# A change to a kernel

A Trainium2 kernel in raw Bass. Each change is traced through the code before it is run; then its result is given, and at the end why.

## The inputs

From the reference program:

~~~python
D_MODEL = 1024
BATCH = 1
SEQ = 128
DEPTH = 2
DEC_BATCH = 1
DEC_SEQ = 256
PAST_LEN = 128
GRID_W = 64
D_MIX = D_MODEL
ATTN_WIDTH = D_MIX // 2
POOL_WIDTH = D_MIX - ATTN_WIDTH
HEAD_DIM = 64
N_HEADS = ATTN_WIDTH // HEAD_DIM
N_KV_HEADS = 2
KV_WIDTH = N_KV_HEADS * HEAD_DIM
POOL_WINDOWS = (2, 4, 8, 16)
N_POOL_GROUPS = len(POOL_WINDOWS)
POOL_GC = POOL_WIDTH // N_POOL_GROUPS
IN_COLS = ATTN_WIDTH + 2 * KV_WIDTH + POOL_WIDTH
D_FF = 2816
N_EXPERTS = 8
TOP_K = 2
D_FF_EXPERT = 2816
N_DENSE = (DEPTH + 1) // 2
N_MOE = DEPTH // 2
Q_BLOCK = 128
ROPE_THETA = 10000.0
EPS = 1e-6
kernel_name = "hybrid_pool_gqa_prefix_diffusion_step"
_drawn_inputs = setup_inputs
def setup_inputs(seed: int = 0) -> dict:
    key = jax.random.key(seed)
    ks = jax.random.split(key, 32)
    f32 = jnp.float32
    def nrm(k, shape, scale=1.0):
        return jax.random.normal(k, shape, f32) * scale
    D = D_MODEL
    return {
        "x_prompt": nrm(ks[0], (BATCH, SEQ, D)),
        "x_sample": nrm(ks[1], (DEC_BATCH, DEC_SEQ, D)),
        "cache_k": nrm(ks[2], (DEC_BATCH, DEPTH, PAST_LEN, N_KV_HEADS, HEAD_DIM)),
        "cache_v": nrm(ks[3], (DEC_BATCH, DEPTH, PAST_LEN, N_KV_HEADS, HEAD_DIM)),
        "c": nrm(ks[4], (DEC_BATCH, D)),
        "c_ctx": nrm(ks[5], (D,)),
        "norm1_w": 1.0 + nrm(ks[6], (DEPTH, D), 0.05),
        "norm2_w": 1.0 + nrm(ks[7], (DEPTH, D), 0.05),
        "ada_w": nrm(ks[8], (DEPTH, D, 6 * D), 0.5 * D ** -0.5),
        "ada_b": nrm(ks[9], (DEPTH, 6 * D), 0.02),
        "w_in": nrm(ks[10], (DEPTH, D, IN_COLS), D ** -0.5),
        "w_o": nrm(ks[11], (DEPTH, D_MIX, D), D_MIX ** -0.5),
        "q_norm_w": 1.0 + nrm(ks[12], (DEPTH, HEAD_DIM), 0.05),
        "k_norm_w": 1.0 + nrm(ks[13], (DEPTH, HEAD_DIM), 0.05),
        "pool_w": nrm(ks[14], (DEPTH, N_POOL_GROUPS, POOL_GC, POOL_GC), POOL_GC ** -0.5),
        "pool_scale": 1.0 + nrm(ks[15], (DEPTH, POOL_WIDTH), 0.1),
        "ffn_w1": nrm(ks[16], (N_DENSE, D, D_FF), D ** -0.5),
        "ffn_w3": nrm(ks[17], (N_DENSE, D, D_FF), D ** -0.5),
        "ffn_w2": nrm(ks[18], (N_DENSE, D_FF, D), D_FF ** -0.5),
        "router_w": nrm(ks[19], (N_MOE, D, N_EXPERTS), D ** -0.5),
        "router_b": nrm(ks[20], (N_MOE, N_EXPERTS), 0.01),
        "moe_w1": nrm(ks[21], (N_MOE, N_EXPERTS, D, D_FF_EXPERT), D ** -0.5),
        "moe_w3": nrm(ks[22], (N_MOE, N_EXPERTS, D, D_FF_EXPERT), D ** -0.5),
        "moe_w2": nrm(ks[23], (N_MOE, N_EXPERTS, D_FF_EXPERT, D), D_FF_EXPERT ** -0.5),
    }
def setup_inputs(seed=0):
    import zlib
    import numpy as np
    out = dict(_drawn_inputs(seed))
    spreads = {}
    factors = {'cache_k': 3.165, 'cache_v': 3.021, 'q_norm_w': 8.0, 'router_b': 22.444}
    for name, (base, spread) in spreads.items():
        noise = np.random.default_rng([zlib.crc32(name.encode()), seed]).standard_normal(out[name].shape)
        drawn = base * np.exp(spread * noise) if base else spread * noise
        out[name] = __import__('jax').numpy.asarray(drawn.astype(out[name].dtype))
    for name, factor in factors.items():
        out[name] = (out[name] * factor).astype(out[name].dtype)
    return out
~~~

## The kernel

This version passes the check below. Parts that the changes do not touch are left out, as marked.

~~~python
import concourse.bass as bass
from concourse import mybir
from contextlib import ExitStack
import numpy as np
P = 128
D = 1024
KD = D // P
DEPTH = 2
N_PROMPT, N_SAMPLE, PAST = 128, 256, 128
N = N_PROMPT + N_SAMPLE
NT = N // P
HD = 64
N_HEADS, N_KV = 8, 2
ATTN = N_HEADS * HD
KV_W = N_KV * HD
POOL_W = D - ATTN
WINDOWS = (2, 4, 8, 16)
NG = len(WINDOWS)
IN_COLS = ATTN + 2 * KV_W + POOL_W
FF = 2816
NF = FF // P
NE = 8
GRID_W = 64
THETA = 10000.0
EPS = 1e-6
SLOTS = 6
SPLIT = 3
UCOLS = 256
UNIT = KD * UCOLS
MODS = 6 * KD
ADA_UNITS = 6 * D // UCOLS
MIX_UNITS = 6 + D // UCOLS
GROUPS = NF // 2
FF_UNITS = 3 * GROUPS
ITEM = 6
NQ = ATTN // P
NQK = NQ + N_KV
PAD = max(WINDOWS) // 2
PADW = PAD + N_PROMPT + PAD + N_SAMPLE + PAD
SEQS = ((0, N_PROMPT), (N_PROMPT, N))
PADDED = (PAD, 2 * PAD + N_PROMPT)
UNITS = [(t, h) for t in range(NT) for h in range(N_HEADS)]
NU = len(UNITS)
C_ID, C_ONE, C_BLK, C_PERM, C_TRI = 0, P, 2 * P, 3 * P, 4 * P
C_IOTA = 5 * P
C_RANK = C_IOTA + N
C_SEL = C_RANK + NE
N_CONST = C_SEL + 2
M_COS, M_SIN, M_INV = 0, N_SAMPLE, 2 * N_SAMPLE
N_MTAB = M_INV + NG * N
# ... lines 51 to 79 left out
def build(nc, x_prompt, x_sample, cache_k, cache_v, c, c_ctx, norm1_w, norm2_w, ada_w, ada_b,
# ... lines 81 to 86 left out
    ALU = mybir.AluOpType
    ACT = mybir.ActivationFunctionType
    AX = mybir.AxisListType
    ds = bass.ds
    ctx = ExitStack()
    with ctx:
        def sb(name, shape, dt=f32):
            return ctx.enter_context(nc.sbuf_tensor(name, shape, dt))
        def sem(name):
            return ctx.enter_context(nc.semaphore(name))
        ring = sb("ring", [P, SLOTS, UNIT])
        w_hi = sb("w_hi", [P, SPLIT, UNIT], f32r)
        w_lo = sb("w_lo", [P, SPLIT, UNIT], f32r)
# ... lines 100 to 120 left out
        def part(t, at, *dims):
            n = int(np.prod(dims))
            v = t[:, at:at + n]
            if len(dims) == 2:
                return v.rearrange("p (a b) -> p a b", a=dims[0])
            if len(dims) == 3:
                return v.rearrange("p (a b c) -> p a b c", a=dims[0], b=dims[1])
            return v
# ... lines 129 to 156 left out
        mtab = part(tables, 0, N_MTAB)
        pw = part(tables, N_MTAB, DEPTH * NG, P)
        bank = [ctx.enter_context(nc.psum_tensor(f"bank{i}", [P, 512], f32)) for i in range(8)]
        ident = const[:, C_ID:C_ID + P]
# ... lines 161 to 167 left out
        R_CTX, R_C, R_PS, R_QN, R_KN, R_END = 0, KD, 2 * KD, 2 * KD + DEPTH * NG, 2 * KD + DEPTH * NG + 2, 2 * KD + DEPTH * NG + 4
        def adab(l):
            return cols[:, 0, l * MODS:(l + 1) * MODS]
        def normw(n):
            a = DEPTH * MODS + (n % 2) * DEPTH * KD + (n // 2) * KD
            return cols[:, 0, a:a + KD]
        slot_full = [sem(f"slot_full{s}") for s in range(SLOTS)]
        A0 = [0, ADA_UNITS + MIX_UNITS + FF_UNITS]
        M0 = [a + ADA_UNITS for a in A0]
        F0 = [m + MIX_UNITS for m in M0]
        def slot(i):
            return ring[:, i % SLOTS, :]
        def block(i):
            return slot(i).rearrange("p (k n) -> p k n", k=KD)
        def loads(i):
            def n(u):
                for l in range(DEPTH):
                    if u == M0[l] + 2:
                        return 4
                    if u >= F0[l] and (l == 1 or u < F0[0] + FF_UNITS):
                        return 2 if (u - F0[l]) % 3 < 2 else 1
                return 1
            return sum(n(u) for u in range(i % SLOTS, i + 1, SLOTS))
        def wait_unit(eng, i, turns=0):
            if isinstance(turns, int):
                eng.wait_ge(slot_full[i % SLOTS], 16 * loads(i))
            else:
                per_turn = loads(i + 2 * FF_UNITS) - loads(i)
                eng.wait_ge(slot_full[i % SLOTS], turns * (16 * per_turn) + 16 * (loads(i) - per_turn))
        def order(i):
            return i - ADA_UNITS * (1 if i < A0[1] else 2)
        def split_count(sems, i, turns=0):
            n = order(i) // SPLIT + 1
            per_turn = 2 * FF_UNITS // SPLIT
            return sems[order(i) % SPLIT], n if isinstance(turns, int) else turns * per_turn + (n - per_turn)
        def hi_of(i):
            return w_hi[:, order(i) % SPLIT, :]
        def lo_of(i):
            return w_lo[:, order(i) % SPLIT, :]
        s_x, s_const, s_mtab, s_rows, s_pw, s_cache, s_router = map(
            sem, ("x_in", "const_in", "mtab_in", "rows_in", "pw_in", "cache_in", "router_in"))
        s_xt, s_xa, s_xv = sem("x_transposed"), sem("x_kept_act"), sem("x_kept_dve")
        s_colsT, s_cols, s_cond = sem("cols_transposed"), sem("cols_kept"), sem("cond_silu")
        s_pad = sem("pads_zeroed")
        s_dve, s_act, s_pool = sem("dve_step"), sem("act_step"), sem("pool_step")
        per = lambda name, n=DEPTH: [sem(f"{name}{i}") for i in range(n)]
        s_ada, s_mod, s_apk, s_apm = per("ada_done"), per("mod_ready"), per("ada_kept"), per("ada_summed")
        s_c0 = sem("cond_zeroed")
        s_hi, s_lo = per("weights_hi", SPLIT), per("weights_lo", SPLIT)
        s_naf, s_nhi = sem("norm_affine"), sem("norm_hi")
        s_nsq, s_nss, s_nvar, s_nstd, s_nt, s_nh = map(sem, (
# ... lines 219 to 232 left out
        S = {n: sem(f"ff_{n}") for n in ("first", "up", "silu", "mul", "tr", "g_hi", "g_lo", "down",
                                          "y_act", "y_dve", "back", "x_add")}
        def item(part, g, s, ns):
            return part * (ITEM * GROUPS) + ITEM * g + (s + 1) * (ITEM // ns)
# ... lines 237 to 243 left out
        N_ROW_LOADS, N_CACHE_LOADS = 10, 3 * DEPTH
        def by_count(eng, e, body, none=False):
# ... lines 246 to 248 left out
            with eng.Else():
                with eng.If(n <= 2 * P):
                    body(2)
                with eng.Else():
                    if not none:
                        body(3)
                    else:
                        with eng.If(n <= N):
                            body(3)
                        with eng.Else():
                            body(0)
        def gather_banks(ns):
            return (0, 2, 3) if ns < 3 else (0,)
        blockctx = ctx.enter_context(nc.Block())
        @blockctx.sync
        def _(sp):
            def free(i):
                u = i - SLOTS
                if u < 0:
                    return
                for l in range(DEPTH):
                    if A0[l] <= u < M0[l]:
                        sp.wait_ge(s_ada[l], u - A0[l] + 1)
                        return
                sp.wait_ge(*split_count(s_lo, u))
            def columns(i, w, a, n=UCOLS):
                free(i)
                sp.dma_start(block(i)[:, :, 0:n],
                             w[:, a:a + n].rearrange("(k p) n -> p k n", p=P)).then_inc(slot_full[i % SLOTS], 16)
            def ff_unit(i, j, w1, w3, w2):
                g, kind = j // 3, j % 3
                full = slot_full[i % SLOTS]
                if kind < 2:
                    dst = slot(i).rearrange("p (k m n) -> p k m n", k=KD // 2, m=2)
                    r = kind * (D // 2)
                    for m, w in enumerate((w1, w3)):
                        sp.dma_start(dst[:, :, m, :], w[r:r + D // 2, g * UCOLS:(g + 1) * UCOLS].rearrange(
                            "(k p) n -> p k n", p=P)).then_inc(full, 16)
                else:
                    sp.dma_start(slot(i).rearrange("p (f n) -> p f n", f=2),
                                 w2[g * 2 * P:(g + 1) * 2 * P, :].rearrange("(f p) n -> p f n", p=P)).then_inc(full, 16)
            for l in range(DEPTH):
                for u in range(ADA_UNITS):
                    columns(A0[l] + u, ada_w[l], u * UCOLS)
                m = M0[l]
                columns(m, w_in[l], 0)
                columns(m + 1, w_in[l], UCOLS)
                free(m + 2)
                dst = block(m + 2).rearrange("p k (g r n) -> p k g r n", g=N_KV, r=2)
                for g in range(N_KV):
                    src = w_in[l][:, ATTN + g * HD:ATTN + (g + 1) * HD].rearrange("(k p) n -> p k n", p=P)
                    for r in range(2):
                        sp.dma_start(dst[:, :, g, r, :], src).then_inc(slot_full[(m + 2) % SLOTS], 16)
                columns(m + 3, w_in[l], ATTN + 2 * KV_W)
                columns(m + 4, w_in[l], ATTN + 2 * KV_W + UCOLS)
                columns(m + 5, w_in[l], ATTN + KV_W, KV_W)
                for u in range(D // UCOLS):
                    columns(m + 6 + u, w_o[l], u * UCOLS)
                if l == 0:
                    for j in range(FF_UNITS):
                        free(F0[0] + j)
                        ff_unit(F0[0] + j, j, ffn_w1[0], ffn_w3[0], ffn_w2[0])
            with sp.Fori(1, NE // 2 + 1) as turn:
                for q in range(2):
                    w1, w3, w2 = (w[0, ds(2 * turn - 2 + q, 1)].rearrange("o k n -> (o k) n")
                                  for w in (moe_w1, moe_w3, moe_w2))
                    for j in range(FF_UNITS):
                        i = F0[1] + q * FF_UNITS + j
                        sp.wait_ge(*split_count(s_lo, i - SLOTS, turn))
                        ff_unit(i, j, w1, w3, w2)
            sp.wait_ge(s_ya, NT)
            sp.wait_ge(s_yv, NT)
            sp.dma_start(y_prompt[0], y_sb[:, 0, :]).then_inc(s_out, 16)
            sp.dma_start(y_sample[0].rearrange("(t p) d -> p t d", p=P), y_sb[:, 1:NT, :]).then_inc(s_out, 16)
            sp.wait_ge(s_out, 32)
            for l in range(DEPTH):
                sp.wait_ge(s_kv[l], 32)
        @blockctx.tensor
        def _(pe):
# ... lines 328 to 339 left out
            def three(out, a_hi_, a_lo_, b_hi_, b_lo_, first, last):
                mm(out, a_hi_, b_hi_, start=first, stop=False)
                mm(out, a_hi_, b_lo_, start=False, stop=False)
                return mm(out, a_lo_, b_hi_, start=False, stop=last)
            def wait_split(i, turns=0):
                pe.wait_ge(*split_count(s_lo, i, turns))
            def split_block(t, i):
                return t(i).rearrange("p (k n) -> p k n", k=KD)
            def ada(l):
# ... lines 349 to 354 left out
                for u in range(ADA_UNITS + 1):
                    if u < ADA_UNITS:
                        wait_unit(pe, A0[l] + u)
                        if u >= 2:
                            pe.wait_ge(s_apk[l], u - 1)
# ... lines 360 to 372 left out
            def norm(n):
                for k in range(KD):
                    pe.wait_ge(s_nsq, n * KD + k + 1)
                    last = mm(bank[0][:, 0:N], ones, hf[:, k, :], start=(k == 0), stop=(k == KD - 1))
                last.then_inc(s_nss, 1)
            def projections(l):
                m = M0[l]
                nchunk = NQK + NG + 1
                for j in range(nchunk + 3):
                    if j < nchunk:
                        u = m + j // 2
                        if j % 2 == 0:
                            wait_split(u)
                        wh, wl = split_block(hi_of, u), split_block(lo_of, u)
                        if 3 <= j < NQK + 3:
                            pe.wait_ge(s_sq[l], j - 2)
                        elif j >= NQK + 3:
                            pe.wait_ge(s_u[l], j - 2 - NQK)
                        n = slice(j % 2 * P, (j % 2 + 1) * P)
                        for k in range(KD):
                            if j == 0:
                                pe.wait_ge(s_nh, 2 * l * KD + k + 1)
                            last = three(bank[j % 3][:, 0:N], wh[:, k, n], wl[:, k, n], a_hi[:, k, :], a_lo[:, k, :],
                                         k == 0, k == KD - 1)
                        last.then_inc(s_proj[l], 1)
                    i = j - 1
                    if 0 <= i < NQK:
                        pe.wait_ge(s_sq[l], i + 1)
                        if i >= 2:
                            pe.wait_ge(s_var[l], i - 1)
                        mm(bank[3 + i % 2][:, 0:N], blocks, sq[:, i % 3, :], start=True, stop=True).then_inc(s_ss[l], 1)
                    i = j - 3
                    if 0 <= i < NQK:
                        pe.wait_ge(s_qn[l], i + 1)
                        if i >= 2:
                            pe.wait_ge(s_qk[l], i - 1)
                        mm(bank[5 + i % 2][:, 0:N_SAMPLE], perm, qn[:, i, N_PROMPT:N],
                           start=True, stop=True).then_inc(s_rot[l], 1)
                pe.wait_ge(s_vT[l], 1)
                for t in range(NT):
                    last = tr(bank[0][:, t * KV_W:(t + 1) * KV_W], vT[:, t * P:(t + 1) * P], ident)
                last.then_inc(s_vn[l], 1)
                pe.wait_ge(s_var[l], NQK)
                for g in range(N_KV):
                    last = tr(bank[3][:, g * P:(g + 1) * P], qn[:, NQ + g, 0:N_PROMPT], ident)
                last.then_inc(s_kt[l], 1)
                pe.wait_ge(s_cache, 16 * N_CACHE_LOADS)
                for g in range(N_KV):
                    last = tr(bank[4][:, g * P:(g + 1) * P], kc_nat[:, l, g * P:(g + 1) * P], ident)
                last.then_inc(s_kct[l], 1)
            def pooling(l):
                pe.wait_ge(s_pw, 16)
                for g in range(NG):
                    pe.wait_ge(s_d[l], g + 1)
                    if g == 0:
                        pe.wait_ge(s_av[l], NU // 2)
                    if g >= 2:
                        pe.wait_ge(s_pooled[l], g - 1)
                    mm(bank[g % 2][:, 0:N], pw[:, l * NG + g, :], diff[:, g, :],
                       start=True, stop=True).then_inc(s_pool_mm[l], 1)
            def attention(l):
# ... lines 434 to 437 left out
                for s in range(NU + 3):
# ... lines 439 to 463 left out
                    if 0 <= i < NU:
# ... lines 465 to 469 left out
                        b = bank[5 + i // 2 % 2]
                        vs = [v_new[:, 0, :]] if t == 0 else [v_new[:, 1, :], v_new[:, 2, :], vc[:, l, :]]
                        for kt, v in enumerate(vs):
                            last = mm(b[a:a + HD, 0:P], v[:, g * HD:(g + 1) * HD],
# ... lines 474 to 476 left out
            def output(l):
                pe.wait_ge(s_pooled[l], NG)
                for d in range(KD):
                    i = M0[l] + 6 + d // 2
                    if d % 2 == 0:
                        wait_split(i)
                    if d >= 4:
                        pe.wait_ge(s_x1[l], d - 3)
                    wh, wl = split_block(hi_of, i), split_block(lo_of, i)
                    n = slice(d % 2 * P, (d % 2 + 1) * P)
                    for k in range(KD):
                        last = three(bank[2 + d % 4][:, 0:N], wh[:, k, n], wl[:, k, n], a_hi[:, k, :], a_lo[:, k, :],
                                     k == 0, k == KD - 1)
                    last.then_inc(s_wo[l], 1)
            def feed_forward(part, F, turns, ns):
                def down(g, s):
                    B = F + 3 * g + 2
                    if s == 0:
                        wait_split(B, turns)
                    pe.wait_ge(S["g_lo"], item(part, g, s, ns))
                    wh, wl = (t(B).rearrange("p (f n) -> p f n", f=2) for t in (hi_of, lo_of))
                    for f in range(2):
                        for a_, w_ in ((g_hi, wh), (g_hi, wl), (g_lo, wh)):
                            for half in range(2):
                                first = g == 0 and f == 0 and a_ is g_hi and w_ is wh
                                final = g == GROUPS - 1 and f == 1 and a_ is g_lo
                                last = mm(bank[6 - 2 * s + half][:, :], a_[:, f, :],
                                          w_[:, f, half * 512:(half + 1) * 512], start=first, stop=final)
                    last.then_inc(S["down"], ITEM // ns)
                before = None
                for g in range(GROUPS):
                    for s in range(ns):
                        for k in range(KD):
                            U = F + 3 * g + k // 4
                            if s == 0 and k % 4 == 0:
                                wait_split(U, turns)
                            wh, wl = (t(U).rearrange("p (k n) -> p k n", k=KD // 2)[:, k % 4, :]
                                      for t in (hi_of, lo_of))
                            tile = slice(s * P, (s + 1) * P)
                            last = three(bank[0][:, :], a_hi[:, k, tile], a_lo[:, k, tile], wh, wl,
                                         k == 0, k == KD - 1)
                            if k == 3 and s == ns - 1:
                                last.then_inc(S["first"], 1)
                        last.then_inc(S["up"], ITEM // ns)
                        if before:
                            down(*before)
                        pe.wait_ge(S["mul"], item(part, g, s, ns))
                        for f in range(2):
                            last = tr(bank[1][:, f * P:(f + 1) * P], g_nat[:, f * P:(f + 1) * P], ident)
                        last.then_inc(S["tr"], ITEM // ns)
                        before = (g, s)
                return lambda: down(*before)
            def dense():
                feed_forward(0, F0[0], 0, NT)()
                pe.wait_ge(S["y_act"], 1)
                pe.wait_ge(S["y_dve"], 1)
                for d in range(KD):
                    if d >= 4:
                        pe.wait_ge(S["x_add"], d - 3)
                    for t in range(NT):
                        last = tr(bank[4 + d % 4][:, t * P:(t + 1) * P], y_sb[:, t, d * P:(d + 1) * P], ident)
                    last.then_inc(S["back"], 1)
# ... lines 539 to 583 left out
            def scatter(e, ns, odd):
                pe.wait_ge(S["y_act"], e + 2)
                pe.wait_ge(S["y_dve"], e + 2)
                for d in range(KD):
                    if d >= 4:
                        pe.wait_ge(S["x_add"], e * KD + KD + d - 3)
                    for s in range(ns):
                        last = mm(bank[4 + d % 4][:, 0:N], y_sb[:, s, d * P:(d + 1) * P],
                                  gatedT[odd][:, s, :], start=(s == 0), stop=(s == ns - 1))
                    last.then_inc(S["back"], 1)
# ... lines 594 to 609 left out
            by_count(pe, slice(0, 1), lambda ns: gather(0, ns, gather_banks(1), 0))
            def expert(turn, q, ns):
                e = 2 * turn - 2 + q
                pe.wait_ge(s_gtk, e * ITEM + ITEM)
                last_down = feed_forward(e + 1, F0[1] + q * FF_UNITS, turn, ns)
                def then(ns_next):
                    if ns_next:
                        gather(e + 1, ns_next, gather_banks(ns), 1 - q)
                    last_down()
                    scatter(e, ns, q)
                by_count(pe, e + 1, then, none=True)
# ... lines 621 to 630 left out
        def _(act):
            A = nc.scalar.activation
            steps = [0]
            def step(ins):
                steps[0] += 1
                ins.then_inc(s_act, 1)
                act.wait_ge(s_act, steps[0])
# ... lines 638 to 653 left out
            kcv = kc_nat.rearrange("p l (g r n) -> p l g r n", g=N_KV, r=2)
            for l in range(DEPTH):
                for r in range(2):
                    act.dma_start(kcv[:, l, :, r, :], cache_k[0, l]).then_inc(s_cache, 16)
# ... lines 658 to 660 left out
            for k in range(0, KD, 2):
                act.wait_ge(s_xt, k + 1)
                A(xT[:, k, :], bank[k][:, 0:N], ACT.Copy).then_inc(s_xa, 1)
            act.wait_ge(s_cols, 2)
            act.wait_ge(s_c0, 1)
            A(cond32[:, :, 0], cols[:, 1, R_CTX:R_CTX + KD], ACT.Silu)
            A(cond32[:, :, 1], cols[:, 1, R_C:R_C + KD], ACT.Silu).then_inc(s_cond, 1)
            def ada(l):
                for u in range(ADA_UNITS):
                    act.wait_ge(s_ada[l], u + 1)
                    if u >= 2:
                        act.wait_ge(s_apm[l], u - 1)
                    A(ada_part[:, u % 2, :], bank[4 + u % 2][:, 0:UCOLS], ACT.Copy).then_inc(s_apk[l], 1)
            def hi(i, freed, turns=0):
                wait_unit(act, i, turns)
                if freed:
                    act.wait_ge(*freed)
                A(hi_of(i), slot(i), ACT.Copy).then_inc(s_hi[order(i) % SPLIT], 1)
            def mix_hi(l, u):
                def used(l, v):
                    if v < 0:
                        return (S["first"], GROUPS) if v == -3 else ((S["up"], S["down"])[v + 2], ITEM * GROUPS)
                    return (s_proj[l], min(2 * v + 2, NQK + NG + 1)) if v < 6 else (s_wo[l], 2 * (v - 6) + 2)
                hi(M0[l] + u, used(l, u - 3) if u >= 3 or l == 1 else None)
            def norm(n):
                for k in range(KD):
                    if n == 0:
# ... lines 688 to 690 left out
                    elif n % 2 == 1:
                        act.wait_ge(s_x1[n // 2], k + 1)
                    else:
                        act.wait_ge(S["x_add"], k + 1)
                    A(hf[:, k, :], xT[:, k, :], ACT.Square).then_inc(s_nsq, 1)
                act.wait_ge(s_nvar, n + 1)
                A(rstd[:], rstd[:], ACT.Sqrt).then_inc(s_nstd, 1)
                sh = 0 if n % 2 == 0 else 3 * KD
                for k in range(KD + 1):
                    if k < KD:
# ... lines 701 to 705 left out
                    if k >= 1 and n < 3:
                        act.wait_ge(s_naf, n * KD + k)
                        A(a_hi[:, k - 1, :], hf[:, k - 1, :], ACT.Copy).then_inc(s_nhi, 1)
            def projections(l):
                for u in range(2):
                    mix_hi(l, u + 1)
                for j in range(NQK + 1):
                    if j < NQK:
                        act.wait_ge(s_proj[l], j + 1)
                        if j >= 3:
                            act.wait_ge(s_qn[l], j - 2)
                            act.wait_ge(s_ss[l], j - 2)
                        A(raw[:, j % 3, :], bank[j % 3][:, 0:N], ACT.Copy).then_inc(s_raw[l], 1)
                        A(sq[:, j % 3, :], bank[j % 3][:, 0:N], ACT.Square).then_inc(s_sq[l], 1)
                    if j >= 1:
                        act.wait_ge(s_var[l], j)
                        A(hr[:, (j - 1) % 2, :], hr[:, (j - 1) % 2, :], ACT.Sqrt).then_inc(s_std[l], 1)
                    if j in (1, 3, 5):
                        mix_hi(l, 3 + j // 2)
                act.wait_ge(s_pad, 1)
                for g in range(NG):
                    act.wait_ge(s_proj[l], NQK + g + 1)
                    for (a, b), at in zip(SEQS, PADDED):
                        last = A(upad[:, g, at:at + b - a], bank[(NQK + g) % 3][:, a:b], ACT.Copy)
                    last.then_inc(s_u[l], 1)
                act.wait_ge(s_proj[l], NQK + NG + 1)
                A(vT, bank[(NQK + NG) % 3][:, 0:N], ACT.Copy).then_inc(s_vT[l], 1)
                act.wait_ge(s_vn[l], 1)
                A(v_new, bank[0][:, 0:NT * KV_W].rearrange("p (t n) -> p t n", t=NT), ACT.Copy).then_inc(s_v[l], 1)
                act.wait_ge(s_kct[l], 1)
                A(kcT, bank[4][:, 0:N_KV * PAST].rearrange("p (g n) -> p g n", g=N_KV), ACT.Copy).then_inc(s_kck[l], 1)
                act.wait_ge(s_v[l], 1)
                act.dma_start(new_v[0, l].rearrange("s g n -> s (g n)"), v_new[:, 0, :]).then_inc(s_kv[l], 16)
                act.wait_ge(s_kn[l], 1)
                act.dma_start(new_k[0, l], k_nat[:, :, 0:HD]).then_inc(s_kv[l], 16)
                for u in range(3):
                    mix_hi(l, 6 + u)
            def attention(l):
                for s in range(NU + 4):
# ... lines 745 to 752 left out
                    if 0 <= i < NU:
                        n = N_PROMPT if UNITS[i][0] == 0 else N_SAMPLE + PAST
                        act.wait_ge(s_pt[l], i + 1)
                        if i >= 2:
                            act.wait_ge(s_pv[l], i - 1)
                        A(probsT[:, i % 2, 0:n], bank[3 + i % 2][:, 0:n], ACT.Copy).then_inc(s_ptk[l], 1)
                    i = s - 4
                    if i >= 0 and i % 2 == 1:
                        t, h = UNITS[i]
                        act.wait_ge(s_pv[l], i + 1)
                        A(a_hi[:, h // 2, t * P:(t + 1) * P], bank[5 + i // 2 % 2][:, 0:P], ACT.Copy
                          ).then_inc(s_ah[l], 1)
            def pooling(l):
                for g in range(NG):
                    act.wait_ge(s_pool_mm[l], g + 1)
                    A(a_hi[:, NQ + g, :], bank[g % 2][:, 0:N], ACT.Copy,
                      scale=cols[:, 1, R_PS + l * NG + g:R_PS + l * NG + g + 1]).then_inc(s_pool_hi[l], 1)
            def group_hi(part, F, turns, g, kind):
                if kind < 2:
                    freed = (S["first"], part * GROUPS + g) if kind == 0 else (S["up"], item(part, g, -1, 1))
                else:
                    freed = (S["down"], item(part, g, -1, 1))
                if isinstance(part, int) and g == 0:
                    freed = (s_wo[0], (4, 6, 8)[kind])
                hi(F + 3 * g + kind, freed, turns)
            def feed_forward(part, F, turns, ns, late=False):
                n = ITEM // ns
                for g in range(GROUPS):
                    for s in range(ns):
                        if s == ns - 1 and g + 1 < GROUPS:
                            group_hi(part, F, turns, g + 1, 0)
                        act.wait_ge(S["up"], item(part, g, s, ns))
                        A(silu_h, bank[0][:, 0:UCOLS], ACT.Silu).then_inc(S["silu"], n)
                        if s == ns - 1 and g + 1 < GROUPS:
                            group_hi(part, F, turns, g + 1, 1)
                        if s == 0 and not (late and g == GROUPS - 1):
                            group_hi(part, F, turns, g, 2)
                        act.wait_ge(S["tr"], item(part, g, s, ns))
                        A(g_hi[:], bank[1][:, 0:UCOLS].rearrange("p (f n) -> p f n", f=2), ACT.Copy
                          ).then_inc(S["g_hi"], n)
            def keep_y(part, ns):
                act.wait_ge(S["down"], item(part, GROUPS - 1, ns - 1, ns))
                for s in range(ns):
                    last = A(y_sb[:, s, 0:512], bank[6 - 2 * s][:, :], ACT.Copy)
                last.then_inc(S["y_act"], 1)
            for l in range(DEPTH):
                ada(l)
                mix_hi(l, 0)
# ... lines 801 to 814 left out
            for t in range(NT):
                act.wait_ge(s_hnt, 2 * t + 1)
                A(h_nat[:, t, 0:512], bank[2 * (t % 2)][:, :], ACT.Copy).then_inc(s_hna, 1)
            act.wait_ge(s_dl, 1)
            A(rsmall[:, 3, :], rsmall[:, 2, :], ACT.Exp).then_inc(s_ed, 1)
            act.wait_ge(s_route, 1)
            act.wait_ge(s_wo[1], KD)
            def gathered(e, ns, banks, odd, middle):
                for k in range(KD):
                    if k == KD // 2:
                        middle()
                    act.wait_ge(s_gd, e * KD + k + 1)
                    A(a_hi[:, k, 0:ns * P], bank[banks[k % len(banks)]][:, 0:ns * P], ACT.Copy).then_inc(s_ga, 1)
                for s in range(ns):
                    act.wait_ge(s_gt, e * ITEM + (s + 1) * (ITEM // ns))
                    A(gatedT[odd][:, s, :], bank[banks[s % len(banks)]][:, 0:N], ACT.Copy
                      ).then_inc(s_gtk, ITEM // ns)
# ... lines 832 to 834 left out
            def expert(turn, q, ns):
                e = 2 * turn - 2 + q
                F = F0[1] + q * FF_UNITS
                feed_forward(e + 1, F, turn, ns, late=(ns == 1))
                def then(ns_next):
                    def last_unit():
                        if ns == 1:
                            group_hi(e + 1, F, turn, GROUPS - 1, 2)
                    if ns_next:
                        gathered(e + 1, ns_next, gather_banks(ns), 1 - q, last_unit)
                    else:
                        last_unit()
                    keep_y(e + 1, ns)
                    if ns_next:
                        group_hi(e + 2, F + FF_UNITS, turn, 0, 0)
                        group_hi(e + 2, F + FF_UNITS, turn, 0, 1)
# ... lines 851 to 854 left out
            for t in range(NT):
                act.wait_ge(s_yt, 2 * t + 1)
                A(y_sb[:, t, 0:512], bank[2 * t][:, :], ACT.Copy).then_inc(s_ya, 1)
        @blockctx.gpsimd
        def _(pool):
            steps = [0]
            def step(ins):
                steps[0] += 1
                ins.then_inc(s_pool, 1)
                pool.wait_ge(s_pool, steps[0])
# ... lines 865 to 899 left out
        def _(dve):
            V = nc.vector
            steps = [0]
            def step(ins):
                steps[0] += 1
                ins.then_inc(s_dve, 1)
                dve.wait_ge(s_dve, steps[0])
# ... lines 907 to 913 left out
            def modulation(l):
                dve.wait_ge(s_apm[l], ADA_UNITS)
                step(V.tensor_tensor(mod[:, l, :, :], bank[3][:, 0:2 * MODS].rearrange("p (m c) -> p m c", c=2),
                                     adab(l).unsqueeze(2).to_broadcast((P, MODS, 2)), ALU.add))
                for i in range(2):
                    sc = (1 + 3 * i) * KD
                    last = V.scalar_tensor_tensor(scale_n[:, 2 * l + i], mod[:, l, sc:sc + KD, :], 1.0,
                                                  normw(2 * l + i).unsqueeze(2).to_broadcast((P, KD, 2)),
                                                  ALU.add, ALU.mult)
                last.then_inc(s_mod[l], 1)
                dve.wait_ge(s_mod[l], 1)
            def norm(n):
                dve.wait_ge(s_nss, n + 1)
                V.tensor_scalar(rstd[:], bank[0][:, 0:N], 1.0 / D, EPS, ALU.mult, ALU.add).then_inc(s_nvar, 1)
                dve.wait_ge(s_nstd, n + 1)
                step(V.reciprocal(rstd[:], rstd[:]))
                for k in range(KD):
                    V.tensor_tensor(hf[:, k, :], xT[:, k, :], rstd[:], ALU.mult).then_inc(s_nt, 1)
                if n < 3:
                    for k in range(KD):
                        dve.wait_ge(s_nhi, n * KD + k + 1)
                        V.tensor_tensor(a_lo[:, k, :], hf[:, k, :], a_hi[:, k, :].bitcast(f32), ALU.subtract
                                        ).then_inc(s_nh, 1)
            def lo(i, turns=0):
                dve.wait_ge(*split_count(s_hi, i, turns))
                V.tensor_tensor(lo_of(i), slot(i), hi_of(i).bitcast(f32), ALU.subtract
                                ).then_inc(s_lo[order(i) % SPLIT], 1)
            def projections(l):
                dve.wait_ge(s_mtab, 16)
                for u in range(2):
                    lo(M0[l] + u + 1)
                for j in range(NQK + 2):
                    if j < NQK:
                        dve.wait_ge(s_ss[l], j + 1)
                        if j >= 2:
                            dve.wait_ge(s_qn[l], j - 1)
                        V.tensor_scalar(hr[:, j % 2, :], bank[3 + j % 2][:, 0:N], 1.0 / HD, EPS,
                                        ALU.mult, ALU.add).then_inc(s_var[l], 1)
                    i = j - 1
                    if 0 <= i < NQK:
                        dve.wait_ge(s_std[l], i + 1)
                        step(V.reciprocal(hr[:, i % 2, :], hr[:, i % 2, :]))
                        dve.wait_ge(s_raw[l], i + 1)
                        w = (R_QN if i < NQ else R_KN) + l
                        V.scalar_tensor_tensor(qn[:, i, :], raw[:, i % 3, :], cols[:, 1, w:w + 1], hr[:, i % 2, :],
                                               ALU.mult, ALU.mult).then_inc(s_qn[l], 1)
                    if j in (2, 4, 6):
                        lo(M0[l] + 2 + j // 2)
                    i = j - 2
                    if 0 <= i < NQK:
                        dve.wait_ge(s_rot[l], i + 1)
                        step(V.tensor_tensor(rope_b[:, i % 2, :], bank[5 + i % 2][:, 0:N_SAMPLE],
                                             mtab[:, M_SIN:M_SIN + N_SAMPLE], ALU.mult))
                        dve.wait_ge(s_ra[l], i + 1)
                        V.tensor_tensor(qn[:, i, N_PROMPT:N], rope_a[:, i % 2, :], rope_b[:, i % 2, :],
                                        ALU.add).then_inc(s_qk[l], 1)
                dve.wait_ge(s_kt[l], 1)
                V.tensor_copy(k_nat[:], bank[3][:, 0:N_KV * P].rearrange("p (g n) -> p g n", g=N_KV)
                              ).then_inc(s_kn[l], 1)
                for u in range(3):
                    lo(M0[l] + 6 + u)
# ... lines 975 to 997 left out
            def pooling(l):
                for g in range(NG):
                    dve.wait_ge(s_pool_hi[l], g + 1)
                    w = R_PS + l * NG + g
                    V.scalar_tensor_tensor(a_lo[:, NQ + g, :], bank[g % 2][:, 0:N], cols[:, 1, w:w + 1],
                                           a_hi[:, NQ + g, :].bitcast(f32), ALU.mult, ALU.subtract
                                           ).then_inc(s_pooled[l], 1)
            def add_x(src, ready, first, g, l, done, chunks=range(KD)):
                for d in chunks:
                    dve.wait_ge(ready, first + d + 1)
                    for q, (a, b) in enumerate(SEQS):
                        last = V.scalar_tensor_tensor(xT[:, d, a:b], src(d)[:, a:b], mod[:, l, g + d, q:q + 1],
                                                      xT[:, d, a:b], ALU.mult, ALU.add)
                    last.then_inc(done, 1)
            def feed_forward(part, F, turns, ns, late=False, halfway=None):
                n = ITEM // ns
                for g in range(GROUPS):
                    if g == GROUPS // 2 and halfway:
                        halfway()
                    for s in range(ns):
                        if s == ns - 1 and g + 1 < GROUPS:
                            lo(F + 3 * (g + 1), turns)
                        dve.wait_ge(S["silu"], item(part, g, s, ns))
                        V.tensor_tensor(g_nat, silu_h, bank[0][:, UCOLS:2 * UCOLS], ALU.mult).then_inc(S["mul"], n)
                        if s == ns - 1 and g + 1 < GROUPS:
                            lo(F + 3 * (g + 1) + 1, turns)
                        if s == 0 and not (late and g == GROUPS - 1):
                            lo(F + 3 * g + 2, turns)
                        dve.wait_ge(S["g_hi"], item(part, g, s, ns))
                        V.tensor_tensor(g_lo[:], bank[1][:, 0:UCOLS].rearrange("p (f n) -> p f n", f=2),
                                        g_hi[:].bitcast(f32), ALU.subtract).then_inc(S["g_lo"], n)
            def keep_y(part, ns):
                dve.wait_ge(S["down"], item(part, GROUPS - 1, ns - 1, ns))
                for s in range(ns):
                    last = V.tensor_copy(y_sb[:, s, 512:D], bank[7 - 2 * s][:, :])
                last.then_inc(S["y_dve"], 1)
            def routing():
# ... lines 1035 to 1044 left out
                def first_largest(x, largest, out):
                    step(V.reduce_max(largest, x, AX.X))
                    step(V.tensor_tensor(eq, x, wide(largest), ALU.is_equal))
                    step(V.tensor_tensor(key, eq, rk, ALU.mult))
                    step(V.reduce_max(m(5), key, AX.X))
                    step(V.tensor_tensor(out, key, wide(m(5)), ALU.is_equal))
# ... lines 1051 to 1072 left out
            def one_hot(e, now):
                V.tensor_copy(cur[:].rearrange("p (o i t) -> p o i t", o=1, i=2), route[:, now, :, :]
                              ).then_inc(s_cur, 1)
                dve.wait_ge(s_cur, e + 1)
                for t in range(NT):
                    V.tensor_scalar(onehot[:, t, :], iota, cur[:, t:t + 1], None, ALU.is_equal)
                for t in range(NT):
                    last = V.tensor_scalar(gated[:, t, :], iota, cur[:, t:t + 1],
                                           cur[:, NT + t:NT + t + 1], ALU.is_equal, ALU.mult)
                last.then_inc(s_oh, 1)
            def gathered(e, ns, banks, middle):
                for k in range(KD):
                    if k == KD // 2:
                        middle()
                    dve.wait_ge(s_ga, e * KD + k + 1)
                    V.tensor_tensor(a_lo[:, k, 0:ns * P], bank[banks[k % len(banks)]][:, 0:ns * P],
                                    a_hi[:, k, 0:ns * P].bitcast(f32), ALU.subtract).then_inc(s_gv, 1)
            def expert(turn, q, ns):
                e = 2 * turn - 2 + q
                F = F0[1] + q * FF_UNITS
                def next_one_hot():
                    dve.wait_ge(s_gt, e * ITEM + ITEM)
                    one_hot(e + 1, ds(e + 1, 1))
                feed_forward(e + 1, F, turn, ns, late=(ns == 1), halfway=next_one_hot)
                def then(ns_next):
                    def last_unit():
                        if ns == 1:
                            lo(F + FF_UNITS - 1, turn)
                    def add(chunks):
                        add_x(lambda d: bank[4 + d % 4], S["back"], e * KD + KD, 5 * KD, 1, S["x_add"], chunks)
# ... lines 1103 to 1143 left out
_INS = ("x_prompt", "x_sample", "cache_k", "cache_v", "c", "c_ctx", "norm1_w", "norm2_w", "ada_w", "ada_b",
        "w_in", "w_o", "q_norm_w", "k_norm_w", "pool_w", "pool_scale", "ffn_w1", "ffn_w3", "ffn_w2",
        "router_w", "router_b", "moe_w1", "moe_w3", "moe_w2")
_OUTS = ((1, N_PROMPT, D), (1, N_SAMPLE, D), (1, DEPTH, N_PROMPT, N_KV, HD), (1, DEPTH, N_PROMPT, N_KV, HD))
def kernel(**inputs):
# ... lines 1149 to 1153 left out
    for name in _INS + tuple(tables):
        a = np.ascontiguousarray(tables[name] if name in tables else inputs[name])
        arrays[f"in_{name}"] = a
        args.append(nc.dram_tensor(f"in_{name}", a.shape, mybir.dt.from_np(a.dtype), kind="ExternalInput").ap())
    for i, shape in enumerate(_OUTS):
        args.append(nc.dram_tensor(f"out_{i}", shape, mybir.dt.float32, kind="ExternalOutput").ap())
# ... lines 1160 to 1163 left out
~~~

## The check

Each version is built for the chip and then run in the instruction-level simulator with its race detector on. The run must end, and the outputs must be finite and agree with the reference within bounds. A version can fail by a data race, a semaphore race, a deadlock, NaN or inf, wrong values, a read of memory that it has not written, or a refusal by the build. The simulator fills memory that was never written with NaN and refuses most reads of bytes that still belong to an earlier tile. The race detector takes semaphore waits and drains, with what follows from them, as order. Queue order serves between TensorE's matmuls and transposes, except in the row-tile case below; on another engine it does not order a compute instruction's write after an earlier compute instruction's read, whatever the distance. It also counts as data races, when nothing orders them, two engines on one PSUM bank and 32-partition quadrant, reads included; two matmuls from different row tiles of one tiling mode into one bank and quadrant; and two Pool instructions in which different Q7 cores both read or both write the same 16 partitions, the cores being counted from each operand's start partition. A wait on an engine's compute instruction covers its earlier compute instructions. Most reads of SBUF or PSUM bytes last written under another tensor's name are refused, padding included.

## Change 1, to the kernel above

~~~diff
--- before.py
+++ after.py
@@ -32,6 +32,8 @@
 MIX_UNITS = 6 + D // UCOLS
 GROUPS = NF // 2
 FF_UNITS = 3 * GROUPS
+LOADS = ([(0, 0), (0, 1)] + [(g + (k < 2), k) for g in range(GROUPS - 1) for k in range(3)]
+         + [(GROUPS - 1, 2)])
 ITEM = 6
 NQ = ATTN // P
 NQK = NQ + N_KV
@@ -185,7 +187,7 @@
                     if u == M0[l] + 2:
                         return 4
                     if u >= F0[l] and (l == 1 or u < F0[0] + FF_UNITS):
-                        return 2 if (u - F0[l]) % 3 < 2 else 1
+                        return 2 if LOADS[(u - F0[l]) % FF_UNITS][1] < 2 else 1
                 return 1
             return sum(n(u) for u in range(i % SLOTS, i + 1, SLOTS))
         def wait_unit(eng, i, turns=0):
@@ -194,16 +196,23 @@
             else:
                 per_turn = loads(i + 2 * FF_UNITS) - loads(i)
                 eng.wait_ge(slot_full[i % SLOTS], turns * (16 * per_turn) + 16 * (loads(i) - per_turn))
-        def order(i):
-            return i - ADA_UNITS * (1 if i < A0[1] else 2)
+        def split_no(i):
+            for l in range(DEPTH):
+                if M0[l] <= i < F0[l]:
+                    return i - (l + 1) * ADA_UNITS
+            l = 0 if i < A0[1] else 1
+            part, j = divmod(i - F0[l], FF_UNITS)
+            return F0[l] - (l + 1) * ADA_UNITS + part * FF_UNITS + LOADS[j][0] * 3 + LOADS[j][1]
+        def unit(F, g, kind):
+            return F + LOADS.index((g, kind))
         def split_count(sems, i, turns=0):
-            n = order(i) // SPLIT + 1
+            n = split_no(i) // SPLIT + 1
             per_turn = 2 * FF_UNITS // SPLIT
-            return sems[order(i) % SPLIT], n if isinstance(turns, int) else turns * per_turn + (n - per_turn)
+            return sems[split_no(i) % SPLIT], n if isinstance(turns, int) else turns * per_turn + (n - per_turn)
         def hi_of(i):
-            return w_hi[:, order(i) % SPLIT, :]
+            return w_hi[:, split_no(i) % SPLIT, :]
         def lo_of(i):
-            return w_lo[:, order(i) % SPLIT, :]
+            return w_lo[:, split_no(i) % SPLIT, :]
         s_x, s_const, s_mtab, s_rows, s_pw, s_cache, s_router = map(
             sem, ("x_in", "const_in", "mtab_in", "rows_in", "pw_in", "cache_in", "router_in"))
         s_xt, s_xa, s_xv = sem("x_transposed"), sem("x_kept_act"), sem("x_kept_dve")
@@ -276,7 +285,7 @@
                 sp.dma_start(block(i)[:, :, 0:n],
                              w[:, a:a + n].rearrange("(k p) n -> p k n", p=P)).then_inc(slot_full[i % SLOTS], 16)
             def ff_unit(i, j, w1, w3, w2):
-                g, kind = j // 3, j % 3
+                g, kind = LOADS[j]
                 full = slot_full[i % SLOTS]
                 if kind < 2:
                     dst = slot(i).rearrange("p (k m n) -> p k m n", k=KD // 2, m=2)
@@ -308,13 +317,17 @@
                     for j in range(FF_UNITS):
                         free(F0[0] + j)
                         ff_unit(F0[0] + j, j, ffn_w1[0], ffn_w3[0], ffn_w2[0])
+            sp.wait_ge(*split_count(s_lo, F0[1] - 1))
             with sp.Fori(1, NE // 2 + 1) as turn:
                 for q in range(2):
                     w1, w3, w2 = (w[0, ds(2 * turn - 2 + q, 1)].rearrange("o k n -> (o k) n")
                                   for w in (moe_w1, moe_w3, moe_w2))
                     for j in range(FF_UNITS):
                         i = F0[1] + q * FF_UNITS + j
-                        sp.wait_ge(*split_count(s_lo, i - SLOTS, turn))
+                        if i - SLOTS < F0[1]:
+                            sp.wait_ge(*split_count(s_lo, i - SLOTS + 2 * FF_UNITS, turn - 1))
+                        else:
+                            sp.wait_ge(*split_count(s_lo, i - SLOTS, turn))
                         ff_unit(i, j, w1, w3, w2)
             sp.wait_ge(s_ya, NT)
             sp.wait_ge(s_yv, NT)
@@ -490,7 +503,7 @@
                     last.then_inc(s_wo[l], 1)
             def feed_forward(part, F, turns, ns):
                 def down(g, s):
-                    B = F + 3 * g + 2
+                    B = unit(F, g, 2)
                     if s == 0:
                         wait_split(B, turns)
                     pe.wait_ge(S["g_lo"], item(part, g, s, ns))
@@ -507,7 +520,7 @@
                 for g in range(GROUPS):
                     for s in range(ns):
                         for k in range(KD):
-                            U = F + 3 * g + k // 4
+                            U = unit(F, g, k // 4)
                             if s == 0 and k % 4 == 0:
                                 wait_split(U, turns)
                             wh, wl = (t(U).rearrange("p (k n) -> p k n", k=KD // 2)[:, k % 4, :]
@@ -675,7 +688,7 @@
                 wait_unit(act, i, turns)
                 if freed:
                     act.wait_ge(*freed)
-                A(hi_of(i), slot(i), ACT.Copy).then_inc(s_hi[order(i) % SPLIT], 1)
+                A(hi_of(i), slot(i), ACT.Copy).then_inc(s_hi[split_no(i) % SPLIT], 1)
             def mix_hi(l, u):
                 def used(l, v):
                     if v < 0:
@@ -774,7 +787,7 @@
                     freed = (S["down"], item(part, g, -1, 1))
                 if isinstance(part, int) and g == 0:
                     freed = (s_wo[0], (4, 6, 8)[kind])
-                hi(F + 3 * g + kind, freed, turns)
+                hi(unit(F, g, kind), freed, turns)
             def feed_forward(part, F, turns, ns, late=False):
                 n = ITEM // ns
                 for g in range(GROUPS):
@@ -937,7 +950,7 @@
             def lo(i, turns=0):
                 dve.wait_ge(*split_count(s_hi, i, turns))
                 V.tensor_tensor(lo_of(i), slot(i), hi_of(i).bitcast(f32), ALU.subtract
-                                ).then_inc(s_lo[order(i) % SPLIT], 1)
+                                ).then_inc(s_lo[split_no(i) % SPLIT], 1)
             def projections(l):
                 dve.wait_ge(s_mtab, 16)
                 for u in range(2):
@@ -1016,13 +1029,13 @@
                         halfway()
                     for s in range(ns):
                         if s == ns - 1 and g + 1 < GROUPS:
-                            lo(F + 3 * (g + 1), turns)
+                            lo(unit(F, g + 1, 0), turns)
                         dve.wait_ge(S["silu"], item(part, g, s, ns))
                         V.tensor_tensor(g_nat, silu_h, bank[0][:, UCOLS:2 * UCOLS], ALU.mult).then_inc(S["mul"], n)
                         if s == ns - 1 and g + 1 < GROUPS:
-                            lo(F + 3 * (g + 1) + 1, turns)
+                            lo(unit(F, g + 1, 1), turns)
                         if s == 0 and not (late and g == GROUPS - 1):
-                            lo(F + 3 * g + 2, turns)
+                            lo(unit(F, g, 2), turns)
                         dve.wait_ge(S["g_hi"], item(part, g, s, ns))
                         V.tensor_tensor(g_lo[:], bank[1][:, 0:UCOLS].rearrange("p (f n) -> p f n", f=2),
                                         g_hi[:].bitcast(f32), ALU.subtract).then_inc(S["g_lo"], n)
~~~

### Trace

Step 1. The hunks, in order.
- `LOADS`: a list of (group, kind) in load order.
- `loads`: the DMA count per unit now comes from `LOADS[...]`; touches every `slot_full` target.
- `order` becomes `split_no`, and `unit(F, g, kind)` is added; touches `s_hi`, `s_lo`, and the slots of `w_hi`/`w_lo`.
- `ff_unit`: which weights go into ring unit `i`.
- sync: a new wait before the loop, and a new form for the first six waits of each turn.
- PE: `B` and `U` go through `unit`.
- ACT: `hi`, `group_hi`. DVE: `lo` and its three calls.
No new buffer, bank or operand shape.

Step 2. Constants. GROUPS = 11 and FF_UNITS = 33. ADA_UNITS = 24 and MIX_UNITS = 10, so A0 = [0, 67], M0 = [24, 91], F0 = [34, 101]. `LOADS` has 2 + 30 + 1 = 33 entries: 0:(0,0), 1:(0,1), 2:(1,0), 3:(1,1), 4:(0,2), 5:(2,0), 6:(2,1), 7:(1,2), ..., 27:(9,1), 28:(8,2), 29:(10,0), 30:(10,1), 31:(9,2), 32:(10,2). Each pair appears once, so `LOADS.index` is a true inverse.

Step 3. Does `split_no` keep the old numbering? Mix units 24..33 give 0..9 and 91..100 give 43..52. Dense unit (g,k) gives 10+3g+k; expert unit gives 53+33·part+3g+k. The old `order(F+3g+k)` gave the same numbers. The split buffers and the `freed` waits in `group_hi` therefore refer to the same slots: dense kind 0 is 10 % 3 = 1, last used by mix unit 7, and `(s_wo[0], (4, 6, 8)[kind])` gives 4 = 2·(7−6)+2. That is consistent.

Step 4. `slot_full` targets. `ff_unit` issues two DMAs for kind < 2 and one otherwise, by `LOADS[j]`; `loads` counts by `LOADS[(u - F0[l]) % FF_UNITS][1]`. With `i = F0[1] + q*33 + j` the remainder is `j`. For units 67..100 the l = 0 clause fails on `u < F0[0] + FF_UNITS` and the l = 1 clause on `u >= F0[l]`, so they count 1, except 93 which counts 4. A turn is 66 units, 11 per slot, and `LOADS` repeats every 33, so `per_turn` is the same each turn. At turn 1 the target is 16·loads(i). The counts agree.

Step 5. Does each reader find the right data in the ring? ACT `hi(unit(F, g, kind))` reads slot `unit % 6`, where SP put that (g, kind). DVE `lo(unit(...))` uses the same index. The remaining `lo(F + FF_UNITS - 1, turn)` in `last_unit` is index 32 = (10,2), the intended unit, and ACT's counterpart `group_hi(..., GROUPS - 1, 2)` maps there too. A next-expert unit at `F + FF_UNITS` or one beyond is index 0 or 1, that is (0,0) and (0,1), unchanged. DVE lines 1103 to 1143 and ACT 832 to 834 are left out; nothing is concluded from them.

Step 6. Ring reuse outside the loop. `free(i)` waits `split_count(s_lo, i - 6)`. Load 42 (index 8) waits for unit 36 = (1,0): split_no 13, `s_lo[1] >= 5`. Kind 0 of the dense part sits on `s_lo[1]`: mix units 1, 4, 7 give three increments, (0,0) the fourth, (1,0) the fifth. Exact. Units 67..72 wait for dense indices 27..32, each on its own count. `lo` waits on `s_hi` for the same unit first, so ACT's read of the slot is covered as well.

Step 7. The first turn of the loop. Slots for i = 101..106 last held mix units 95..100. SP waits beforehand on unit 100: split_no 52, `s_lo[1] >= 18`. All `s_lo` increments come from DVE compute instructions, and a wait on an engine's compute instruction covers its earlier compute instructions, so the splits of 95..99, including `lo(M0[l] + 6 + u)` in `projections`, are ordered before the loads. Could another increment be the 18th? Splits 1, 4, ..., 52 are 18 numbers, and the next on that semaphore is expert (0,2), 55, which cannot precede its load.

Step 8. In-loop waits at turn 1 for i = 101..106: arguments 161..166 are part 1, indices 27..32, with split_no 114, 112, 116, 117, 115, 118. With `turn - 1` = 0 these ask n − 22, the counts of 48, 46, 50, 51, 49, 52. All are at most 52, hence already met. At turn 2 they ask for n itself: the previous occupant of that slot, since 66 % 6 = 0. For i = 107, unit 101 is split 53, `s_lo[2]`, count turn·22 + (18 − 22) = 18 at turn 1: mix splits 2..50 give 17, and 53 gives the 18th. The last trip, i = 166, waits for 160, index 26 of part 1 = (9,0), split 113. Exact too.

Step 9. Can the pre-loop wait hang? Unit 100 is loaded earlier in SP's order, and its split needs `s_wo[1] >= 2`, which needs layer 1 attention and mix units. No expert weight is involved on the printed lines.

Step 10. Order of use against order of load. For ns = 1 ACT and DVE take (g+1,0), (g+1,1), (g,2), exactly `LOADS`. For ns = 3, as in `dense`, `s == 0` takes (g,2) before `s == ns - 1` takes (g+1,0). Does the six-slot ring stall? Index 4 = (0,2) is needed after indices 0 and 1; loads 0..5 need no dense unit freed. Then (1,0), (1,1), then (1,2) = index 7, which needs indices 0 and 1 freed: done. In general (g,2) is index 3g+4; loading up to it needs indices through 3g−2 split, which are (g−1,0), (g−1,1) and (g−2,2), all used before (g,2). At (8,2) = 28, index 22 = (6,2) is done. At an expert boundary, index 4 of the new part needs index 31 = (9,2) of the old one: done. No cycle for ns = 1, 2 or 3.

Step 11. `late` for ns = 1: (10,2) waits until `middle`. Its load, index 32, needs index 26 = (9,0), split long before; SP's loads 33 and 34 need 27 and 28. The gather between does not wait on the ring. Closed.

Step 12. PE waits `wait_split(unit(F, g, k // 4))`; its semaphore and count equal the old ones by step 3. `turn - 1` is arithmetic of the same sort as `2 * turn - 2`, and its smallest target is 16, positive.

Step 13. Weighing. The riskiest access is SP's overwrite of slots for units 101..106 across turns; it is closed by `sp.wait_ge(*split_count(s_lo, F0[1] - 1))` for turn 1 and the `+ 2 * FF_UNITS, turn - 1` form afterwards. The next risk, a ring stall for ns > 1, closes by the index bound in step 10. No fault is found on the printed lines; the forecast is a pass, with the remainder for unseen callers.

Verdict before the run: it passes the check (chance of passing: 91 in 100).

### Result

The version passed the check.

## Why change 1 passed

A near version failed with a data race:

~~~text
RaceCondition: Single-core race (core 0)
WRITE(ring) without proper synchronization with prior op READ(ring) which is DVE instruction #714, but this WRITE is only synchronized with DVE instructions through #712. The current op is SDMA packets on HWDGE queue of SP (qSPDynamicHW) engines 0,1,2,3,4,5,6,7,8,9,10,11,12,13,14,15 (#239 on engine 0).
Prior Instruction I-20520 : DVE TensorTensor wait:S[weights_hi0]>=R[DVE_tmp_20517] out=[dt.float32r@w_lo_set:[[6144, 128], [1, 2048]]] in=[dt.float32@ring_set+10240:[[12288, 128], [1, 2048]], dt.float32@w_hi_set:[[6144, 128], [1, 2048]]] op=AluOpType.subtract  update:S[weights_lo0]++1
[cut]
~~~

From that version to this one:

~~~diff
--- before.py
+++ after.py
@@ -318,4 +318,5 @@
                         free(F0[0] + j)
                         ff_unit(F0[0] + j, j, ffn_w1[0], ffn_w3[0], ffn_w2[0])
+            sp.wait_ge(*split_count(s_lo, F0[1] - 1))
             with sp.Fori(1, NE // 2 + 1) as turn:
                 for q in range(2):
@@ -324,5 +325,8 @@
                     for j in range(FF_UNITS):
                         i = F0[1] + q * FF_UNITS + j
-                        sp.wait_ge(*split_count(s_lo, i - SLOTS, turn))
+                        if i - SLOTS < F0[1]:
+                            sp.wait_ge(*split_count(s_lo, i - SLOTS + 2 * FF_UNITS, turn - 1))
+                        else:
+                            sp.wait_ge(*split_count(s_lo, i - SLOTS, turn))
                         ff_unit(i, j, w1, w3, w2)
             sp.wait_ge(s_ya, NT)
~~~

Reordering the loads by `LOADS` breaks the assumption that ring order equals split order. The place most easily broken is the first six loads of a turn from `turn` 2.

In the near version unit 101 waits `split_count(s_lo, i - SLOTS, turn)` with unit 95. That is split 47, so at turn 2 `s_lo[2] >= 38`, reached by split 113, (9,0). But the slot's occupant is unit 161, `LOADS[27]` = (9,1), split 114. The message fits exactly: `ring_set+10240` is slot 5 = 101 % 6, `weights_lo0` is 114 % 3, and #714 follows #712, with the `g_nat` multiply between `lo(unit(F, g + 1, 0), turns)` and `lo(unit(F, g + 1, 1), turns)`. With `ns` above 1 in the old part, units 103 and 104 fall one split short likewise; with `ns` 1 it is unit 102 instead, because (8,2) is then split after (9,1) (not run).

The fix names the occupant: `i - SLOTS + 2 * FF_UNITS, turn - 1` gives `s_lo[0] >= 39` at turn 2. In the old order unit 161 was split 113, so the old wait was exact.

The deciding rule, from the check and the message: the wait must cover the DVE read of the slot's last occupant.

At turn 1 the six waits reach splits 48, 46, 50, 51, 49, 52, which in sequence cover 47 to 52. So the wait before the loop is redundant by count (not run).

On a chip. No chip run of this version is shown, and a pass in the simulator leaves that open.

The trace in hindsight. The forecast was right. Step 8 decided it: it matched the `turn - 1` targets to each slot's previous occupant.

Step 8, "mix splits 2..50 give 17": the count holds, but 11 of those are dense (11 to 41) and 6 are mix.

Step 10, "In general (g,2) is index 3g+4": true to g = 9; (10,2) is index 32, which step 11 uses.

Step 13 credits turn 1 to the wait before the loop; the loop's own waits already suffice there. It never worked out which occupants the old form would miss.

Steps 9 and 11 lean on partly left-out attention and gather lines; the pass settles these doubts about stalls for the simulated run.

To carry over. When loads into a ring are reordered against the order in which a counter advances, recompute each reuse wait from the slot's actual previous occupant, especially where a loop's wraparound stands in for it with units from before the loop.
